# A change to a kernel

A Trainium2 kernel in raw Bass. Each change is traced through the code before it is run; then its result is given, and at the end why.

## The inputs

From the reference program:

~~~python
D_MODEL = 1024
BATCH = 1
SEQ = 512
DEPTH = 2
DA_HEADS = 4
DA_QK = 64
DA_V = 2 * DA_QK
DA_WIDTH = DA_HEADS * DA_V
ROPE_DIM = DA_QK // 4
ROPE_THETA = 500000.0
Q_BLOCK = 128
SC_WIDTH = 256
SC_CONV = 3
S5_WIDTH = 256
S5_GROUP = 16
S5_GROUPS = S5_WIDTH // S5_GROUP
S5_STATE = 64
M2_HEADS = 4
M2_HEAD_DIM = 64
M2_WIDTH = M2_HEADS * M2_HEAD_DIM
M2_GROUPS = 2
M2_STATE = 128
M2_CONV = 4
M2_CHUNK = 128
M2_XBC = M2_WIDTH + 2 * M2_GROUPS * M2_STATE
D_MIX = DA_WIDTH + SC_WIDTH + S5_WIDTH + M2_WIDTH
OFF_Q = 0
OFF_K = OFF_Q + DA_WIDTH
OFF_V = OFF_K + DA_WIDTH
OFF_SC = OFF_V + DA_WIDTH
OFF_S5 = OFF_SC + 3 * SC_WIDTH
OFF_M2Z = OFF_S5 + S5_WIDTH
OFF_M2XBC = OFF_M2Z + M2_WIDTH
OFF_M2DT = OFF_M2XBC + M2_XBC
D_PROJ = OFF_M2DT + M2_HEADS
D_FF = 2816
FFN_CONV = 3
EPS = 1e-6
kernel_name = "hybrid_parallel_heads_diffattn_shortconv_s5_ssd"
~~~

The reference program's inputs, by name, type and shape:

~~~text
x: float32 [1, 512, 1024]
ln1_g: float32 [2, 1024]
w_in: float32 [2, 1024, 3588]
qk_norm_g: float32 [2, 2, 64]
da_lambda: float32 [2, 4, 64]
subln_g: float32 [2, 128]
sc_conv_w: float32 [2, 3, 256]
s5_lam_re: float32 [2, 16, 64]
s5_lam_im: float32 [2, 16, 64]
s5_log_dt: float32 [2, 16]
s5_b_re: float32 [2, 16, 64, 16]
s5_b_im: float32 [2, 16, 64, 16]
s5_c_re: float32 [2, 16, 16, 64]
s5_c_im: float32 [2, 16, 16, 64]
s5_d: float32 [2, 256]
s5_w_glu: float32 [2, 256, 256]
s5_b_glu: float32 [2, 256]
m2_conv_w: float32 [2, 4, 768]
m2_conv_b: float32 [2, 768]
m2_dt_bias: float32 [2, 4]
m2_a_log: float32 [2, 4]
m2_d: float32 [2, 4]
m2_norm_g: float32 [2, 256]
w_out: float32 [2, 1280, 1024]
ln2_g: float32 [2, 1024]
ffn_w_gate: float32 [2, 1024, 2816]
ffn_w_up: float32 [2, 1024, 2816]
ffn_conv_w: float32 [2, 3, 2816]
ffn_w_down: float32 [2, 2816, 1024]
~~~

## The kernel

This version passes the check below. Parts that the changes do not touch are left out, as marked.

~~~python
from contextlib import ExitStack
import numpy as np
import concourse.bass as bass
from concourse import mybir
F32 = mybir.dt.float32
F32R = mybir.dt.float32r
BF16 = mybir.dt.bfloat16
ALU = mybir.AluOpType
ACT = mybir.ActivationFunctionType
AX = mybir.AxisListType.X
L = 2
D, T, P = 1024, 512, 128
KD = D // P
NQ = T // P
HEADS, QK = 4, 64
ROPE = 16
THETA = 500000.0
SJ, SH = 8, 32
M2H, M2P = 4, 64
FF, FHALF = 22, 11
MIXA, MIXB, MIXC, MIXD = 0, 4, 6, 8
MIXED = 10
# ... lines 23 to 28 stand in the diff
NIN = 28
FINE, COARSE = 32, 16
NT = FINE + COARSE
NEG = -1e30
INV2PI = float(np.float32(1 / (2 * np.pi)))
ROUND = float(1.5 * 2**23)
C1 = 6.28125
C2 = float(np.float32(np.round((2 * np.pi - C1) * 2**21) / 2**21))
C3 = float(np.float32(2 * np.pi - C1 - C2))
PI_CAP = 3.1415925
CONSTS, _o = {}, 0
for _name, _n in [("ident", P), ("ones", P), ("tri", P), ("perm", P), ("block", P), ("cap", P), ("eps", 1)]:
    CONSTS[_name] = slice(_o, _o + _n)
    _o += _n
NCONST = _o
PARAMS, _o = {}, 0
for _name, _n in [("g1", KD), ("g2", KD), ("qkg", 2), ("subg", 1), ("oneml", 1), ("scw", 6),
# ... lines 46 to 49 left out
NPAR = _o
PRE, _o = {}, 0
for _name, _n in [("dal", 4 * QK), ("lre", SJ), ("lim", SJ), ("ldt", SJ), ("linit", 1), ("steps", NT),
                  ("mask", P)]:
    PRE[_name] = slice(_o, _o + _n)
    _o += _n
NPRE = _o
def build(nc, A):
    with ExitStack() as ctx:
        arena_end = [0]
        def sb(name, shape, dt=F32, at=None):
# ... lines 61 to 67 left out
        def sem(name):
            return ctx.enter_context(nc.semaphore(name))
# ... lines 70 to 86 left out
        pad = sb("pad", [P, 2, 4 + T])
        G = sb("G", [P, 6, T])
        rbc = sb("rbc", [P, T])
        ssum = sb("ssum", [P, T])
        sA, sB, sC, sD = [sb(f"s5{n}", [P, T], at=offsets["mh"] + i * T * 4) for i, n in enumerate("abcd")]
        sE, rotc, rots, s5t = [sb(f"s5{n}", [P, T], at=offsets["ml"] + i * T * 4) for i, n in enumerate("efgh")]
# ... lines 93 to 96 left out
        def early(name, shape, dt=F32):
# ... lines 98 to 100 left out
        pre = early("pre", [P, L, NPRE])
        ph0, kk0, lo0 = [early(n, [P, L * SJ, NT]) for n in ("phase", "turns", "phase_low")]
        lprod = early("lprod", [P, 2, QK])
        lam2 = early("lam2", [P, L, 2])
        s8 = early("s8", [P, 16, L, SJ])
        thh = early("thh", [P, L * SJ], F32R)
# ... lines 107 to 109 left out
        factors = sb("factors", [P, 2, L, SJ])
# ... lines 111 to 115 left out
        rot = sb("rot", [P, L, 2, SJ, NT])
        rho_all = sb("rho_all", [P, L, SJ])
        permg = sb("permg", [P, 2, P])
        par_all = sb("par_all", [P, L, NPAR])
        cst = sb("cst", [P, NCONST])
        rotary = sb("rotary", [P, 2, T])
        cbf = sb("cbf", [P, 2, P], BF16)
# ... lines 123 to 129 left out
        ident, ones, tri, perm, block1, cap = [
            cst[:, CONSTS[k]] for k in ("ident", "ones", "tri", "perm", "block", "cap")]
        cosT, sinT = rotary[:, 0, :], rotary[:, 1, :]
        eps = cst[:, CONSTS["eps"]]
        adt = s16[:, 3, :]
        dve_bank = [sem(f"dve_bank{b}") for b in range(8)]
        act_bank = [sem(f"act_bank{b}") for b in range(8)]
        dve_free = [sem(f"dve_free{b}") for b in range(8)]
        act_free = [sem(f"act_free{b}") for b in range(8)]
# ... lines 139 to 151 stand in the diff
            sem(n) for n in ("wdt_ready", "dt_ready", "dt_abs", "dt_exp", "adt_ready")]
        conv_out, xbc_silu, decay_go, decay_exp, z_silu = [
            sem(n) for n in ("conv_out", "xbc_silu", "decay_go", "decay_exp", "z_silu")]
        xbt_ready, logs_ready, m2_exp, mix_ready, mix_read = [
            sem(n) for n in ("xbt_ready", "logs_ready", "m2_exp", "mix_ready", "mix_read")]
        yz_ready, m2sq_ready, m2_rms = sem("yz_ready"), sem("m2sq_ready"), sem("m2_rms")
        tab_full, tab_free, cf_ready = sem("tab_full"), sem("tab_free"), sem("cf_ready")
        s5w_ready, s5w_read, s5im_ready, s5x_ready, s5x_read, s5_summed, y_ready, gelu_done, glu_full = [
            sem(n) for n in ("s5w_ready", "s5w_read", "s5im_ready", "s5x_ready", "s5x_read", "s5_summed",
                             "y_ready", "gelu_done", "glu_full")]
        em_full, em_high, mixed_ready = sem("em_full"), sem("em_high"), sem("mixed_ready")
        sqk_ready, qk_rms, qk_done, v_ready = [sem(n) for n in ("sqk_ready", "qk_rms", "qk_done", "v_ready")]
        exp_go, exp_done, probs_ready, probs_turned = [
            sem(n) for n in ("exp_go", "exp_done", "probs_ready", "probs_turned")]
        head_copied, osq_ready, head_ln, onorm_done = [
            sem(n) for n in ("head_copied", "osq_ready", "head_ln", "onorm_done")]
        g_ready, g_silu, h_ready, h_high, hid_ready = [
            sem(n) for n in ("g_ready", "g_silu", "h_ready", "h_high", "hid_ready")]
# ... lines 170 to 175 left out
        def chain(own):
            at = [0]
            def step(i):
                i.then_inc(own, 1)
# ... lines 180 to 183 left out
        def unit_out_of(l, s):
            return l * (NIN + 4 * FHALF) + s + 1
        def par_of(l, name, i=0, n=1):
            return par_all[:, l, PARAMS[name][0] + i:PARAMS[name][0] + i + n]
        G_FIRST, G_IN, G_OE, G_OL, G_GU, G_DN = (A["w_first"], KD * P), (A["w_in"], KD * P), \
            (A["w_oe"], KEARLY * P), (A["w_ol"], HEADS * P), \
            (A["w_gu"], KD * P), (A["w_dn"], FHALF * P)
        UNITS = []
        for _l in range(L):
            UNITS += [(G_FIRST, _l, i) for i in range(2)] + [(G_IN, _l, i) for i in range(NIN - 2)]
            UNITS += [(G_OE, _l, i) for i in range(8)] + [(G_OL, _l, i) for i in range(8)]
            for _h in range(2):
                UNITS += [(G_GU, _l, _h * 2 * FHALF + i) for i in range(2 * FHALF)]
                UNITS += [(G_DN, _l, _h * 8 + i) for i in range(8)]
        COLS = [group[1] for group, _, _ in UNITS]
# ... lines 199 to 214 stand in the diff
                        flat = "p a b c -> p (a b c)" if name != "wglu" else "p a b -> p (a b)"
                        sp.dma_start(dst[:].rearrange(flat), A[name][l]).then_inc(mats_full, 16)
            for i in range(KD):
                sp.wait_ge(resid, L * 4 * KD - KD + i + 1)
                sp.dma_start(A["out"][:, i, :], x[:, i, :]).then_inc(out_done, 16)
            sp.wait_ge(out_done, 16 * KD)
        @blk.gpsimd
        def _(pool):
            nth = counter()
            own, owned = chain(pool_own)
            tt = nc.gpsimd.tensor_tensor
            unit = iter(range(len(UNITS)))
            temp_free = []
            def low():
                g = next(unit)
                p, cols = g % 2, COLS[g]
                pool.wait_ge(wh_full, g + 1)
                if g >= 2:
# ... lines 233 to 260 stand in the diff
                if j:
                    pool.wait_ge(s5_summed, l * SJ + j)
                tt(s5im[:, :], sB[:, :], sn, ALU.mult)
                pool.wait_ge(*temp_free.pop())
                tt(s5t[:, :], sD[:, :], cs, ALU.mult).then_inc(s5w_read, 1)
                pool.wait_ge(s5w_read, l * SJ + j + 1)
                tt(s5im[:, :], s5im[:, :], s5t[:, :], ALU.add).then_inc(s5im_ready, 1)
                temp_free.append((s5im_ready, l * SJ + j + 1))
            def output_matrix(l):
                cs = [P, SJ, SH]
                c_re, c_im = [cmat[:, l, i].rearrange("p (b c) -> p b c", b=SJ) for i in range(2)]
                f_re, f_im = [factors[:, i, l].unsqueeze(2).broadcast_to(cs) for i in range(2)]
                t = [G[:, 2 + i // 2, (i % 2) * SJ * SH:(i % 2 + 1) * SJ * SH].rearrange("p (a b) -> p a b", a=SJ)
                     for i in range(4)]
                tt(t[0], c_re, f_re, ALU.mult)
                own(tt(t[1], c_im, f_im, ALU.mult))
                tt(t[2], c_re, f_im, ALU.mult)
                own(tt(t[3], c_im, f_re, ALU.mult))
                pool.wait_ge(pool_own, owned())
                tt(cf[:, 0], t[0], t[1], ALU.add)
                tt(cf[:, 1], t[2], t[3], ALU.subtract).then_inc(cf_ready, 1)
            for l in range(L):
# ... lines 283 to 291 stand in the diff
                s5_imaginary(l, SJ - 1)
                for _ in range(16 + 2 * (2 * FHALF + 8)):
                    low()
        @blk.tensor
        def _(pe):
# ... lines 297 to 300 left out
            number = iter(range(len(UNITS)))
# ... lines 302 to 305 left out
            def unit(p, K, hi, lo, out, ready=None):
# ... lines 307 to 310 left out
                parts = [range(K)] if ready is None else [range(K - 1), [K - 1]]
                for part, ks in enumerate(parts):
                    for k in ks:
                        if ready is not None:
                            pe.wait_ge(ready, nth(ready))
                        mm(bank[p][:, :], wh[:, p, k * P:(k + 1) * P], lo[:, k, :], start=(k == 0), stop=False)
# ... lines 317 to 320 left out
                    if part == 0:
                        pe.wait_ge(wl_full, g + 1)
                    for k in ks:
                        w = mm(bank[p][:, :], wl[:, p, k * P:(k + 1) * P], hi[:, k, :], start=False, stop=(k == K - 1))
                w.then_inc(unit_done, 1)
            def units(n, K, hi, lo, out, ready=None):
# ... lines 327 to 332 stand in the diff
            def dt_rows():
                pe.wait_ge(wdt_ready, nth(wdt_ready))
                claim(5, dve_free[5])
                for n, (a, b) in enumerate(((wdth, xl), (wdth, xh), (wdtl, xh))):
# ... lines 337 to 340 left out
            def dt_turn():
                pe.wait_ge(dve_free[5], raised(dve_free[5], 0))
                claim(5, dve_free[5])
                for t in range(NQ):
                    w = nc.tensor.transpose(bank[5][:, t * M2H:(t + 1) * M2H], G[0:M2H, 5, t * P:(t + 1) * P],
                                            ident[0:M2H, 0:M2H])
                w.then_inc(dve_bank[5], 1)
            def s5_in(l, j):
                if j == 0:
                    pe.wait_ge(unit_out, unit_out_of(l, 1))
# ... lines 351 to 427 left out
            def qk_mean(t):
# ... lines 429 to 432 left out
                mm(bank[5][:, :], permg[:, t % 2, :], G[:, t % 2, :], start=True, stop=True).then_inc(dve_bank[5], 1)
# ... lines 434 to 439 left out
            def scores(n):
                h, q = n // NQ, n % NQ
                for c in range(2):
# ... lines 443 to 449 left out
                    mm(bank[b][:, last], cbf[:, 0, :], cbf[:, 1, :], start=False, stop=True).then_inc(dve_bank[b], 1)
            def turn(n):
                pe.wait_ge(probs_ready, nth(probs_ready))
                claim(4, probs_turned)
                for k in range(n % NQ + 1):
                    w = nc.tensor.transpose(bank[4][:, k * P:(k + 1) * P], G[:, 2 * (n % 2), k * P:(k + 1) * P], ident)
# ... lines 456 to 463 left out
                           G[:, 4 + n % 2, k * P:(k + 1) * P], start=(k == 0), stop=(k == q))
                if q == NQ - 1:
                    w.then_inc(dve_bank[5], 1)
            def head_sum(b):
# ... lines 468 to 480 stand in the diff
                        dt_turn()
                    if s == 6:
                        m2_sums()
                    if s == 7:
# ... lines 485 to 554 left out
                units(2 * FHALF - 2, KD, xh, xl, unit_out)
                units(8, FHALF, mh, ml, resid, hid_ready)
                units(2 * FHALF, KD, xh, xl, unit_out)
                units(8, FHALF, mh, ml, resid, hid_ready)
        @blk.scalar
        def _(act):
            fn = nc.scalar.activation
            nth = counter()
            unit = iter(range(len(UNITS)))
            normed = iter(range(KD * (2 * L)))
            def prep(n=1):
                for _ in range(n):
                    g = next(unit)
                    p, cols = g % 2, COLS[g]
                    act.wait_ge(raw_full[p], 16 * (g // 2 + 1))
                    if g >= 2:
                        act.wait_ge(wh_free, g - 1)
                    fn(wh[:, p, 0:cols], raw[:, p, 0:cols], ACT.Copy).then_inc(wh_full, 1)
            def norm_tile(l, k, gain, arrived=None):
# ... lines 574 to 581 stand in the diff
                fn(G[:, p, :], x[:, k, :], ACT.Square).then_inc(sq_full, 1)
            logged = counter()
            def rsqrt_mean(out, b, n, done):
                fn(out, bank[b][:, :], ACT.Ln, scale=1.0 / n, bias=eps).then_inc(act_free[b], 1)
                act.wait_ge(act_free[b], logged(act_free[b]))
                fn(out, out, ACT.Exp, scale=-0.5).then_inc(done, 1)
            def rms():
                act.wait_ge(act_bank[7], nth(act_bank[7]))
                rsqrt_mean(rbc[:, :], 7, D, rms_ready)
# ... lines 591 to 619 stand in the diff
                    fn(m2buf[h % 2][1], bank[4][:, :], ACT.Exp).then_inc(m2_exp, 1)
                def m2_square(i):
                    act.wait_ge(yz_ready, nth(yz_ready))
                    fn(xbc[:, 2 + i, :], xbc[:, i, :], ACT.Square).then_inc(m2sq_ready, 1)
                def qk_square(t):
                    act.wait_ge(unit_out, unit_out_of(l, 16 + t))
                    fn(G[:, 2, :], G[:, t % 2, :], ACT.Square).then_inc(sqk_ready, 1)
                def gelu(i):
                    act.wait_ge(y_ready, nth(y_ready))
                    fn(u[:, i, :], u[:, i, :], ACT.Gelu_apprx_tanh).then_inc(gelu_done, 1)
                def v_copy(h):
# ... lines 631 to 638 stand in the diff
                    if 2 <= s <= 7:
                        act.wait_ge(conv_out, nth(conv_out))
                        fn(xbc[:, s - 2, :], G[:, s % 2, :], ACT.Silu).then_inc(xbc_silu, 1)
                    if s == 6:
                        act.wait_ge(decay_go, nth(decay_go))
                        fn(s16[:, 6, :], s16[:, 6, :], ACT.Exp)
                        fn(s16[:, 7, :], s16[:, 5, :], ACT.Exp).then_inc(decay_exp, 1)
                    if 8 <= s <= 9:
                        act.wait_ge(unit_out, unit_out_of(l, s))
                        fn(z[:, s - 8, :], z[:, s - 8, :], ACT.Silu).then_inc(z_silu, 1)
# ... lines 649 to 680 left out
                def head_square():
                    act.wait_ge(head_copied, nth(head_copied))
                    fn(pad[:, 0, 4:4 + T], ssum[:, :], ACT.Square).then_inc(osq_ready, 1)
                def head_log(b):
                    act.wait_ge(act_bank[b], nth(act_bank[b]))
                    fn(rbc[:, :], bank[b][:, :], ACT.Ln, scale=1.0 / P, bias=eps).then_inc(head_ln, 1)
                def head_rms(h):
                    act.wait_ge(head_ln, l * HEADS + h + 1)
                    fn(rbc[:, :], rbc[:, :], ACT.Exp, scale=-0.5).then_inc(onorm_done, 1)
# ... lines 690 to 692 left out
                for n in range(STEPS):
# ... lines 694 to 699 left out
                    fn(G[:, 4 + n % 2, 0:w], bank[4][:, 0:w], ACT.Copy).then_inc(probs_turned, 1)
                    if n == 0:
                        for i, gate in enumerate((sA, sB)):
                            act.wait_ge(act_bank[i], nth(act_bank[i]))
                            fn(gate[:, :], bank[i][:, :], ACT.Sigmoid, bias=par_of(l, "bglu", i)).then_inc(glu_full, 1)
# ... lines 705 to 728 left out
                def ffn_tile(i, first):
# ... lines 730 to 732 left out
                    fn(G[:, 1, :], G[:, 0, :], ACT.Silu).then_inc(g_silu, 1)
                    prep()
                    act.wait_ge(h_ready, nth(h_ready))
                    fn(mh[:, i, :], G[:, 3, :], ACT.Copy).then_inc(h_high, 1)
# ... lines 737 to 744 left out
                        norm_tile(l + 1, k, "g1")
# ... lines 746 to 749 left out
        def _(dve):
            nth = counter()
            own, owned = chain(dve_own)
            tt, ts, stt = nc.vector.tensor_tensor, nc.vector.tensor_scalar, nc.vector.scalar_tensor_tensor
            copy = nc.vector.tensor_copy
            MUL, ADD, SUB = ALU.mult, ALU.add, ALU.subtract
            outs, sums = counter(), counter()
            freed = counter()
            def flat(ap):
                return ap.rearrange("p a b -> p (a b)")
            def after(i):
                own(i)
                dve.wait_ge(dve_own, owned())
            def norm_tile(l, k, gain, summed):
                dve.wait_ge(xh_full, nth(xh_full))
                stt(xl[:, k, :], x[:, k, :], par_of(l, gain, k), xh[:, k, :].bitcast(F32), MUL, SUB).then_inc(xk_ready, 1)
                dve.wait_ge(sq_full, nth(sq_full))
                if k:
                    dve.wait_ge(sq_free, summed - 1)
                tt(ssum[:, :], ssum[:, :], G[:, k % 2, :], ADD).then_inc(sq_free, 1)
            def scaled(out, p):
                dve.wait_ge(unit_done, nth(unit_done))
                tt(out, bank[p][:, :], rbc[:, :], MUL).then_inc(unit_out, 1)
                return outs(unit_out)
            def taps(out, p, weights, bias=None):
                n = len(weights)
                if bias is None:
                    after(ts(out, pad[:, p, 4:4 + T], weights[n - 1], None, MUL))
                else:
                    after(ts(out, pad[:, p, 4:4 + T], weights[n - 1], bias, MUL, ADD))
                for k in range(1, n - 1):
                    after(stt(out, pad[:, p, 4 - k:4 - k + T], weights[n - 1 - k], out, MUL, ADD))
                return stt(out, pad[:, p, 5 - n:5 - n + T], weights[0], out, MUL, ADD)
            def emit_low(tile, buf):
                dve.wait_ge(em_high, nth(em_high))
                tt(ml[:, tile, :], buf, mh[:, tile, :].bitcast(F32), SUB).then_inc(mixed_ready, 1)
            def residual(o, p):
                dve.wait_ge(unit_done, nth(unit_done))
                tt(x[:, o, :], x[:, o, :], bank[p][:, :], ADD).then_inc(resid, 1)
            def finish_x(l, gain):
                after(nc.vector.memset(ssum[:, :], 0.0))
                residual(0, 0)
                for k in range(KD - 1):
# ... lines 793 to 806 stand in the diff
                freed(dve_free[5])
            def m2_dt(l):
                a, e = [s16[:, i, :] for i in (0, 1)]
                by_head = [P, NQ, M2H]
                dve.wait_ge(dve_bank[5], nth(dve_bank[5]))
                tt(a.rearrange("p (a b) -> p a b", a=NQ), bank[5][:, 0:16].rearrange("p (a b) -> p a b", a=NQ),
                   par_of(l, "dtb", 0, M2H).unsqueeze(1).broadcast_to(by_head), ADD).then_inc(dve_free[5], 1)
                dve.wait_ge(dve_free[5], freed(dve_free[5]))
                stt(e, a, -1.0, a, MUL, ALU.max).then_inc(dt_abs, 1)
                own(ts(a, a, 0.0, None, ALU.max))
            def m2_log():
                e, s, sq, rec = [s16[:, i, :] for i in (1, 2, 9, 11)]
                dve.wait_ge(dt_exp, nth(dt_exp))
                after(ts(rec, e, 2.0, None, ADD))
                after(nc.vector.reciprocal(rec, rec))
                after(tt(s, e, rec, MUL))
                own(tt(sq, s, s, MUL))
            def m2_series():
                sq, q = [s16[:, i, :] for i in (9, 10)]
                dve.wait_ge(dve_own, owned())
                after(ts(q, sq, 1.0 / 17, None, MUL))
                for c in (15, 13, 11, 9, 7, 5, 3):
                    after(stt(q, q, 1.0 / c, sq, ADD, MUL))
            def m2_steps():
                a, s, q = [s16[:, i, :] for i in (0, 2, 10)]
                by_head = [P, NQ, M2H]
                dve.wait_ge(dve_own, owned())
                after(stt(q, q, 1.0, s, ADD, MUL))
# ... lines 835 to 850 stand in the diff
                copy(dt, pre[:, :, PRE["ldt"]])
                for l in range(L):
                    dal = pre[:, l, PRE["dal"]].rearrange("p (a b c) -> p a b c", a=2, b=2)
# ... lines 854 to 859 stand in the diff
                own(nc.vector.reciprocal(inv, m2))
                dve.wait_ge(setup_exp_done, 1)
                tt(th, lim, dt, MUL)
# ... lines 863 to 880 stand in the diff
                    after(ts(F, r, 1.0 / 5, 1.0, MUL, ADD))
                    for n in (4, 3, 2):
                        after(tt(F, F, r, MUL))
                        after(ts(F, F, 1.0 / n, 1.0, MUL, ADD))
                    own(tt(F, F, r, MUL))
                elif part <= 5:
                    for _ in range(2):
                        dve.wait_ge(dve_own, owned())
                        own(stt(F, F, 2.0, F, ADD, MUL))
            def s5_values():
                dve.wait_ge(dve_own, owned())
                ts(rho_all[:, :, :], F, 1.0, None, ADD)
                after(tt(lo, kk, kk, MUL))
                lo4 = lo0[:].rearrange("p (l j) n -> p l j n", l=L)
                for l in range(L):
                    w = ts(rot[:, l, 0], lo4[:, l], -2.0, 1.0, MUL, ADD)
                after(w)
                tt(nre, F, rot[:, :, 0, :, 1], MUL)
                after(stt(nim, F, 1.0, rot[:, :, 1, :, 1], ADD, MUL))
                after(stt(nre, lo4[:, :, :, 1], -2.0, nre, MUL, ADD))
                tt(a, nre, lre, MUL)
                tt(b, nim, lim, MUL)
                tt(c, nim, lre, MUL)
                after(tt(d, nre, lim, MUL))
# ... lines 905 to 911 stand in the diff
                cs, sn = [t[:, :] for t in tab[j % 2]]
                dve.wait_ge(tab_full, nth(tab_full))
                dve.wait_ge(dve_bank[2], nth(dve_bank[2]))
                dve.wait_ge(dve_bank[3], nth(dve_bank[3]))
                if l or j:
                    dve.wait_ge(s5x_ready, l * SJ + j)
                if j:
                    dve.wait_ge(s5w_read, l * SJ + j)
                tt(a5, bank[2][:, :], cs, MUL)
                own(tt(b5, bank[3][:, :], sn, MUL))
                tt(c5, bank[3][:, :], cs, MUL).then_inc(dve_free[3], 1)
                tt(d5, bank[2][:, :], sn, MUL).then_inc(dve_free[2], 1)
                dve.wait_ge(dve_own, owned())
                own(tt(a5, a5, b5, ADD))
                dve.wait_ge(dve_free[2], freed(dve_free[2]))
                own(tt(c5, c5, d5, SUB))
                decay = rho_all[:, l, j:j + 1].broadcast_to([P, T])
                dve.wait_ge(dve_own, owned() - 1)
                nc.vector.tensor_tensor_scan(b5, decay, a5, 0.0, MUL, ADD)
                dve.wait_ge(dve_own, owned())
                nc.vector.tensor_tensor_scan(d5, decay, c5, 0.0, MUL, ADD).then_inc(s5w_ready, 1)
            def s5_back(l, j):
                cs, sn = [t[:, :] for t in tab[j % 2]]
                dve.wait_ge(s5w_ready, l * SJ + j + 1)
                tt(a5, b5, cs, MUL)
                w = tt(c5, d5, sn, MUL)
                if j < SJ - 2:
                    w.then_inc(tab_free, 1)
                    dve.wait_ge(tab_free, l * (SJ - 2) + j + 1)
                else:
                    after(w)
                if j:
                    dve.wait_ge(s5x_read, l * SJ + j)
                tt(e5, a5, c5, SUB).then_inc(s5x_ready, 1)
            def s5_finish(l, i):
                dve.wait_ge(s5_summed, l * SJ + 4 * (i + 1))
                stt(u[:, i, :], u[:, i, :], par_of(l, "s5d", i), bank[6][:, :], MUL, ADD).then_inc(y_ready, 1)
            def m2_sums():
                dve.wait_ge(dve_bank[7], nth(dve_bank[7]))
                copy(flat(s16[:, 4:6, :]), bank[7][:, 0:32]).then_inc(dve_free[7], 1)
                dve.wait_ge(dve_free[7], freed(dve_free[7]))
                tt(s16[:, 6, :], s16[:, 5, :], s16[:, 4, :], SUB).then_inc(decay_go, 1)
            hs = [P, M2H, M2P]
            def m2_turned(t):
# ... lines 956 to 965 left out
                if t < NQ - 1:
                    dve.wait_ge(dve_own, owned())
                    tt(xds[:, t], xdt, s16[:, 6, hc].unsqueeze(2).broadcast_to(hs), MUL).then_inc(xbt_ready, 1)
            def m2_state(t):
# ... lines 970 to 975 left out
                else:
                    cd = s16[:, 7, t * M2H:(t + 1) * M2H].unsqueeze(2).broadcast_to(hs)
                    after(tt(hst[:, t], hst[:, t - 1], cd, MUL))
                    tt(hst[:, t], hst[:, t], st, ADD).then_inc(dve_free[5], 1)
# ... lines 980 to 1003 left out
            def m2_pair(l, i):
                dve.wait_ge(mix_read, l * M2H + 2 * i + 2)
                stt(xbc[:, i, :], xbc[:, i, :], par_of(l, "m2d", i), bank[5][:, :], MUL, ADD).then_inc(dve_free[5], 1)
# ... lines 1007 to 1010 left out
            def sc_product(i):
                n = scaled(pad[:, i, 4:4 + T], i)
                dve.wait_ge(unit_out, n)
                after(tt(pad[:, i, 4:4 + T], pad[:, i, 4:4 + T], G[:, 4 + i, :], MUL))
            def sc_conv(l, i):
                dve.wait_ge(dve_own, owned())
                own(taps(G[:, 4 + i, :], i, [par_of(l, "scw", 3 * i + k) for k in range(3)]))
            def sc_gate(i):
                n = scaled(G[:, 0, :], i)
                dve.wait_ge(unit_out, n)
# ... lines 1021 to 1037 left out
            def combine(l, n):
# ... lines 1039 to 1042 left out
                stt(G[:, 2 * s, 0:w], G[:, 2 * s, 0:w], soft[:, s, 4:5], G[:, 2 * s + 1, 0:w],
                    MUL, ADD).then_inc(probs_ready, 1)
            def head_out(l, h):
# ... lines 1046 to 1048 left out
                copy(ssum[:, :], bank[5][:, :]).then_inc(head_copied, 1)
            def head_emit(l, h):
                dve.wait_ge(onorm_done, nth(onorm_done))
                stt(ssum[:, :], ssum[:, :], par_of(l, "subg"), rbc[:, :], MUL, MUL).then_inc(em_full, 1)
                emit_low(MIXA + h, ssum[:, :])
            def ffn_tile(l, half, i):
                n = scaled(pad[:, 0, 4:4 + T], 0)
                w0 = half * FHALF * 3
                dve.wait_ge(unit_out, n)
                taps(G[:, 0, :], 0, [par_of(l, "ffw", i * 3 + (w0 + k)) for k in range(3)]).then_inc(g_ready, 1)
                n = scaled(G[:, 2, :], 1)
                dve.wait_ge(g_silu, nth(g_silu))
                dve.wait_ge(unit_out, n)
# ... lines 1062 to 1085 stand in the diff
                    scaled(u[:, i, :], i)
                dt_scaled()
                for s in range(2, NIN):
                    if 2 <= s <= 7:
                        n = scaled(pad[:, s % 2, 4:4 + T], s % 2)
# ... lines 1091 to 1095 left out
                            m2_series()
                        if s >= 4:
                            dve.wait_ge(xbc_silu, 6 * l + s - 3)
                        dve.wait_ge(unit_out, n)
                        taps(G[:, s % 2, :], s % 2, [par_of(l, "m2w", 4 * (s - 2) + k) for k in range(4)],
# ... lines 1101 to 1112 stand in the diff
                        m2_turned(2)
                        m2_turned(3)
                    if s == 9:
                        m2_logs(l, 0)
# ... lines 1117 to 1196 left out
                    ffn_tile(l, 0, i)
                for o in range(KD):
                    residual(o, o % 2)
                for i in range(FHALF):
# ... lines 1201 to 1206 stand in the diff
                        residual(o, o % 2)
def constants():
    c = np.zeros((P, NCONST), np.float32)
    r = np.arange(P)
    c[:, CONSTS["ident"]] = np.eye(P)
    c[:, CONSTS["ones"]] = 1
    c[:, CONSTS["tri"]] = r[:, None] <= r[None, :]
    perm, cos, sin = np.zeros((P, P)), np.ones((P, T)), np.zeros((P, T))
    inv = (1.0 / (THETA ** (np.arange(0, ROPE, 2, dtype=np.float32) / ROPE))).astype(np.float32)
    ang = np.arange(T, dtype=np.float32)[:, None] * inv[None, :]
    half = ROPE // 2
    for b in range(2):
        for i in range(half):
            lo, hi = b * QK + i, b * QK + half + i
            perm[hi, lo], perm[lo, hi] = -1, 1
            cos[lo], cos[hi] = np.cos(ang[:, i]), np.cos(ang[:, i])
            sin[lo], sin[hi] = np.sin(ang[:, i]), np.sin(ang[:, i])
    c[:, CONSTS["perm"]] = perm
# ... lines 1225 to 1228 left out
def layout(inp):
# ... lines 1230 to 1235 left out
    sc, s5, z, xbc, dt = 1536, 2304, 2560, 2816, 3584
# ... lines 1237 to 1244 left out
    par = np.zeros((P, L, NPAR), np.float32)
# ... lines 1246 to 1250 left out
    put("g1", tiled(inp["ln1_g"]))
    put("g2", tiled(inp["ln2_g"]))
    put("qkg", np.tile(inp["qk_norm_g"], (1, 1, 2)).transpose(0, 2, 1))
# ... lines 1254 to 1269 left out
    pre = np.zeros((P, L, NPRE), np.float32)
# ... lines 1271 to 1280 left out
    for ci, (bn, cn) in enumerate((("s5_b_re", "s5_c_re"), ("s5_b_im", "s5_c_im"))):
        bb = inp[bn].reshape(L, 2, 4, 2, 64, 16)
        cc = inp[cn].reshape(L, SJ, 2, 16, 64)
# ... lines 1284 to 1295 left out
def kernel(**inputs):
# ... lines 1297 to 1301 left out
    A = {k[3:]: nc.dram_tensor(k, a.shape, mybir.dt.from_np(a.dtype), kind="ExternalInput").ap()
         for k, a in arrays.items()}
    A["out"] = nc.dram_tensor("out_x", (P, KD, T), F32, kind="ExternalOutput").ap()
# ... lines 1305 to 1307 left out
~~~

## The check

Each version is built for the chip and then run in the instruction-level simulator with its race detector on. The run must end, and the outputs must be finite and agree with the reference within bounds. A version can fail by a data race, a semaphore race, a deadlock, NaN or inf, wrong values, a read of memory that it has not written, or a refusal by the build. The simulator fills memory that was never written with NaN and refuses most reads of bytes that still belong to an earlier tile.

## Change 1, to the kernel above

~~~diff
--- before.py
+++ after.py
@@ -23,6 +23,7 @@
 KEARLY = MIXED - HEADS
 STEPS = HEADS * NQ
 TABLE_AT = [2, 5, 14, 16, 18, 20, 22, 24]
+FIRST_TABLES = {8: (0, (0,)), 9: (0, (1,)), 11: (1, (0,)), 12: (1, (1,))}
 BESIDE = [3, 5, 7, 9, 11, STEPS - 1]
 HEAD_BANK = [1, 1, 0, 6]
 EPS = 1e-6
@@ -139,13 +140,13 @@
         unit_done, unit_out, resid = sem("unit_done"), sem("unit_out"), sem("resid")
         raw_full = [sem(f"raw_full{p}") for p in range(2)]
         wh_full, wh_free, wl_full = sem("wh_full"), sem("wh_free"), sem("wl_full")
-        x_loaded = [sem("x_loaded_first"), sem("x_loaded_last")]
+        x_loaded = [sem(f"x_loaded{k}") for k in range(KD)]
         pre_loaded, par_loaded, cst_loaded, late_loaded = [
             sem(n) for n in ("pre_loaded", "par_loaded", "cst_loaded", "late_loaded")]
         mats_full, out_done = sem("mats_full"), sem("out_done")
         dve_own, pool_own = sem("dve_own"), sem("pool_own")
-        par_ready, setup_exp, setup_exp_done, phase_ready, phase_sin = [
-            sem(n) for n in ("par_ready", "setup_exp", "setup_exp_done", "phase_ready", "phase_sin")]
+        par_ready, s5_ready, setup_exp, setup_exp_done, phase_ready, phase_sin = [
+            sem(n) for n in ("par_ready", "s5_ready", "setup_exp", "setup_exp_done", "phase_ready", "phase_sin")]
         xh_full, sq_full, sq_free, xk_ready, rms_ready = [
             sem(n) for n in ("xh_full", "sq_full", "sq_free", "xk_ready", "rms_ready")]
         wdt_ready, dt_ready, dt_abs, dt_exp, adt_ready = [
@@ -199,16 +200,23 @@
         blk = ctx.enter_context(nc.Block())
         @blk.sync
         def _(sp):
-            sp.dma_start(pre[:, :, :], A["pre"]).then_inc(pre_loaded, 16)
-            sp.dma_start(par_all[:, :, :], A["par"]).then_inc(par_loaded, 16)
-            sp.dma_start(cst[:, :], A["cst"]).then_inc(cst_loaded, 16)
-            for i in range(KD):
-                sp.dma_start(x[:, i, :], A["x"][:, i, :]).then_inc(x_loaded[i // (KD // 2)], 16)
-            for g, ((src, cols), l, i) in enumerate(UNITS):
+            def weights(g):
+                (src, cols), l, i = UNITS[g]
                 if g >= 2:
                     sp.wait_ge(wl_full, g - 1)
                 sp.dma_start(raw[:, g % 2, 0:cols], src[l, i]).then_inc(raw_full[g % 2], 16)
-                if g % (len(UNITS) // L) == 1:
+            sp.dma_start(par_all[:, :, :], A["par"]).then_inc(par_loaded, 16)
+            for i in range(KD):
+                sp.dma_start(x[:, i, :], A["x"][:, i, :]).then_inc(x_loaded[i], 16)
+                if i == 2:
+                    weights(0)
+            sp.dma_start(cst[:, :], A["cst"]).then_inc(cst_loaded, 16)
+            weights(1)
+            sp.dma_start(pre[:, :, :], A["pre"]).then_inc(pre_loaded, 16)
+            for g in range(2, len(UNITS)):
+                weights(g)
+                if g % (len(UNITS) // L) == 2:
+                    l = g // (len(UNITS) // L)
                     if l:
                         sp.wait_ge(glu_full, 2 * l)
                     for dst, name in ((bmat, "bmat"), (wglu, "wglu")):
@@ -233,28 +241,31 @@
                     pool.wait_ge(unit_done, g - 1)
                 tt(wl[:, p, 0:cols], raw[:, p, 0:cols], wh[:, p, 0:cols].bitcast(F32),
                    ALU.subtract).then_inc(wl_full, 1)
-            def table(l, j):
-                if j < 2:
-                    pool.wait_ge(unit_out, unit_out_of(l, 0))
-                else:
-                    pool.wait_ge(tab_free, l * (SJ - 2) + j - 1)
+            def table(l, j, halves=(0, 1)):
                 shape = [P, COARSE, FINE]
                 cc, sc = [rot[:, l, i, j, FINE:NT].unsqueeze(2).broadcast_to(shape) for i in range(2)]
                 cfn, sfn = [rot[:, l, i, j, 0:FINE].unsqueeze(1).broadcast_to(shape) for i in range(2)]
                 cos, sin = [t[:, :] for t in tab[j % 2]]
                 cos3, sin3, t3 = [t.rearrange("p (a b) -> p a b", a=COARSE) for t in (cos, sin, s5t[:, :])]
-                tt(cos3, cc, cfn, ALU.mult)
-                if temp_free:
+                if 0 in halves:
+                    if j < 2:
+                        pool.wait_ge(unit_out, unit_out_of(l, 0))
+                    else:
+                        pool.wait_ge(tab_free, l * (SJ - 2) + j - 1)
+                    tt(cos3, cc, cfn, ALU.mult)
+                    if temp_free:
+                        pool.wait_ge(*temp_free.pop())
+                    own(tt(t3, sc, sfn, ALU.mult))
+                    pool.wait_ge(pool_own, owned())
+                    own(tt(cos, cos, s5t[:, :], ALU.subtract))
+                    temp_free.append((pool_own, owned()))
+                if 1 in halves:
+                    tt(sin3, sc, cfn, ALU.mult)
                     pool.wait_ge(*temp_free.pop())
-                own(tt(t3, sc, sfn, ALU.mult))
-                pool.wait_ge(pool_own, owned())
-                own(tt(cos, cos, s5t[:, :], ALU.subtract))
-                tt(sin3, sc, cfn, ALU.mult)
-                pool.wait_ge(pool_own, owned())
-                own(tt(t3, cc, sfn, ALU.mult))
-                pool.wait_ge(pool_own, owned())
-                tt(sin, sin, s5t[:, :], ALU.add).then_inc(tab_full, 1)
-                temp_free.append((tab_full, l * SJ + j + 1))
+                    own(tt(t3, cc, sfn, ALU.mult))
+                    pool.wait_ge(pool_own, owned())
+                    tt(sin, sin, s5t[:, :], ALU.add).then_inc(tab_full, 1)
+                    temp_free.append((tab_full, l * SJ + j + 1))
             def s5_imaginary(l, j):
                 cs, sn = [t[:, :] for t in tab[j % 2]]
                 pool.wait_ge(s5w_ready, nth(s5w_ready))
@@ -283,9 +294,14 @@
                 low()
                 for s in range(NIN - 1):
                     low()
-                    if s == 3:
+                    if s == (3 if l else 7):
+                        if l == 0:
+                            pool.wait_ge(s5_ready, 1)
+                            pool.wait_ge(late_loaded, 32)
                         output_matrix(l)
-                    if s in TABLE_AT:
+                    if l == 0 and s in FIRST_TABLES:
+                        table(l, *FIRST_TABLES[s])
+                    elif s in TABLE_AT and (l or s >= 14):
                         table(l, TABLE_AT.index(s))
                     if s == 11 or s == 15 or s >= 17 and s % 2:
                         s5_imaginary(l, 0 if s == 11 else (s - 13) // 2)
@@ -327,6 +343,7 @@
                 for i in range(n):
                     unit(i % 2, K, hi, lo, out, ready if i == 0 else None)
             def rms_sum():
+                pe.wait_ge(cst_loaded, 16)
                 pe.wait_ge(sq_free, nth(sq_free, KD))
                 claim(7, act_free[7])
                 mm(bank[7][:, :], ones, ssum[:, :], start=True, stop=True).then_inc(act_bank[7], 1)
@@ -468,13 +485,13 @@
                 pe.wait_ge(osq_ready, nth(osq_ready))
                 claim(b, head_ln)
                 mm(bank[b][:, :], ones, pad[:, 0, 4:4 + T], start=True, stop=True).then_inc(act_bank[b], 1)
-            pe.wait_ge(par_ready, 1)
             early_hi, early_lo = mh[:, MIXB:MIXED, :], ml[:, MIXB:MIXED, :]
             for l in range(L):
                 unit(0, KD, xh, xl, unit_out, xk_ready)
                 rms_sum()
                 unit(1, KD, xh, xl, unit_out)
                 dt_rows()
+                pe.wait_ge(par_ready, 1)
                 for s in range(2, NIN):
                     unit(s % 2, KD, xh, xl, unit_out)
                     if s == 2:
@@ -574,8 +591,8 @@
                 n, p = next(normed), k % 2
                 if arrived is None:
                     act.wait_ge(resid, nth(resid))
-                elif k % (KD // 2) == 0:
-                    act.wait_ge(*arrived[2 * k // KD])
+                else:
+                    act.wait_ge(arrived[k], 16)
                 fn(xh[:, k, :], x[:, k, :], ACT.Copy, scale=par_of(l, gain, k)).then_inc(xh_full, 1)
                 if n >= 2:
                     act.wait_ge(sq_free, n - 1)
@@ -591,29 +608,22 @@
             def emit(tile, buf):
                 act.wait_ge(em_full, nth(em_full))
                 fn(mh[:, tile, :], buf, ACT.Copy).then_inc(em_high, 1)
-            act.wait_ge(setup_exp, 1)
-            fn(s8[:, 0], s8[:, 0], ACT.Exp)
-            fn(lam2[:, :, :], lam2[:, :, :], ACT.Exp).then_inc(setup_exp_done, 1)
+            act.wait_ge(par_loaded, 16)
+            for k in range(KD):
+                norm_tile(0, k, "g1", x_loaded)
+                if k in (2, KD - 1):
+                    prep()
             act.dma_start(rotary[:, :, :], A["rotary"]).then_inc(late_loaded, 16)
             act.dma_start(cmat[:, :, :, :], A["cmat"]).then_inc(late_loaded, 16)
-            act.wait_ge(par_ready, 1)
-            x_in = [(x_loaded[i], 8 * KD) for i in range(2)]
-            norm_tile(0, 0, "g1", x_in)
-            prep()
-            norm_tile(0, 1, "g1", x_in)
-            prep()
-            for k in range(2, KD):
-                norm_tile(0, k, "g1", x_in)
-            act.wait_ge(phase_ready, 1)
             for l in range(L):
-                fn(rot[:, l, 1].rearrange("p a b -> p (a b)"),
-                   ph0[:, l * SJ:(l + 1) * SJ, :].rearrange("p a b -> p (a b)"), ACT.Sin)
-            fn(kk0[:].rearrange("p a b -> p (a b)"), ph0[:].rearrange("p a b -> p (a b)"), ACT.Sin,
-               scale=0.5).then_inc(phase_sin, 1)
-            for l in range(L):
+                if l:
+                    prep()
+                rms()
                 fn(s16[:, 8, 0:M2H], par_of(l, "alog", 0, M2H), ACT.Exp)
-                prep()
-                rms()
+                if l == 0:
+                    act.wait_ge(setup_exp, 1)
+                    fn(s8[:, 0], s8[:, 0], ACT.Exp)
+                    fn(lam2[:, :, :], lam2[:, :, :], ACT.Exp).then_inc(setup_exp_done, 1)
                 def m2_head(h):
                     act.wait_ge(logs_ready, nth(logs_ready))
                     fn(m2buf[h % 2][0], m2buf[h % 2][0], ACT.Exp)
@@ -631,8 +641,18 @@
                     act.wait_ge(act_bank[4], nth(act_bank[4]))
                     fn(v[:, :, h * P:(h + 1) * P], bank[4][:, :].rearrange("p (t c) -> p t c", t=NQ),
                        ACT.Copy).then_inc(v_ready, 1)
+                def phase_tables():
+                    act.wait_ge(phase_ready, 1)
+                    for i in range(L):
+                        fn(rot[:, i, 1].rearrange("p a b -> p (a b)"),
+                           ph0[:, i * SJ:(i + 1) * SJ, :].rearrange("p a b -> p (a b)"), ACT.Sin)
+                    fn(kk0[:].rearrange("p a b -> p (a b)"), ph0[:].rearrange("p a b -> p (a b)"), ACT.Sin,
+                       scale=0.5).then_inc(phase_sin, 1)
                 for s in range(1, NIN):
-                    prep()
+                    if l or s > 1:
+                        prep()
+                    if l == 0 and s == 6:
+                        phase_tables()
                     if s == 2:
                         act.wait_ge(dt_abs, nth(dt_abs))
                         fn(s16[:, 1, :], s16[:, 1, :], ACT.Exp, scale=-1.0).then_inc(dt_exp, 1)
@@ -793,14 +813,15 @@
                     residual(k + 1, 1 - k % 2)
                     norm_tile(l, k, gain, sums(sq_free))
                 norm_tile(l, KD - 1, gain, sums(sq_free))
+            def turn_matrices(l):
+                for i in range(2):
+                    ts(permg[:, i, :], perm, par_of(l, "qkg", i), None, MUL)
             def parameters(l):
                 w = par_of(l, "wdt", 0, KD * M2H)
                 copy(flat(wdth[:]), w)
                 ts(par_of(l, "subg"), par_of(l, "subg"), par_of(l, "oneml"), None, MUL)
                 after(ts(par_of(l, "qkg"), par_of(l, "qkg"), QK ** -0.5, None, MUL))
                 tt(flat(wdtl[:]), w, flat(wdth[:]).bitcast(F32), SUB).then_inc(wdt_ready, 1)
-                for i in range(2):
-                    ts(permg[:, i, :], perm, par_of(l, "qkg", i), None, MUL)
             def dt_scaled():
                 dve.wait_ge(dve_bank[5], nth(dve_bank[5]))
                 tt(G[0:M2H, 5, :], bank[5][0:M2H, :], rbc[0:M2H, :], MUL).then_inc(dve_free[5], 1)
@@ -835,16 +856,12 @@
                 after(stt(a, q, 2.0, a, MUL, ADD))
                 stt(adt.rearrange("p (a b) -> p a b", a=NQ), a.rearrange("p (a b) -> p a b", a=NQ), -1.0,
                     s16[:, 8, 0:M2H].unsqueeze(1).broadcast_to(by_head), MUL, MUL).then_inc(adt_ready, 1)
-            def reduced(ph, extra, k):
-                if extra is not None:
-                    after(tt(k, ph, extra, ADD))
-                after(ts(k, ph if extra is None else k, INV2PI, ROUND, MUL, ADD))
+            def reduced(ph, k):
+                after(ts(k, ph, INV2PI, ROUND, MUL, ADD))
                 after(ts(k, k, ROUND, None, SUB))
                 for c in (C1, C2, C3):
                     after(stt(ph, k, -c, ph, MUL, ADD))
-                if extra is not None:
-                    after(tt(ph, ph, extra, ADD))
-            dt, r, F, _, th, thl, nre, nim, m2, inv, a, b, c, d, k = [s8[:, i] for i in range(15)]
+            dt, r, F, _, th, thl, nre, nim, m2, inv, a, b, c, d, kt = [s8[:, i] for i in range(15)]
             lre, lim = pre[:, :, PRE["lre"]], pre[:, :, PRE["lim"]]
             ph, kk, lo = [flat(t[:]) for t in (ph0, kk0, lo0)]
             def s5_angles():
@@ -854,6 +871,7 @@
                     after(tt(lprod[:, :, :], dal[:, :, 0, :], dal[:, :, 1, :], MUL))
                     w = nc.vector.tensor_reduce(lam2[:, l, :], lprod[:, :, :], AX, ADD)
                     after(w) if l + 1 < L else w.then_inc(setup_exp, 1)
+            def s5_rates():
                 tt(m2, lre, lre, MUL)
                 after(tt(a, lim, lim, MUL))
                 after(tt(m2, m2, a, ADD))
@@ -863,18 +881,27 @@
                 tt(r, lre, dt, MUL)
                 after(tt(mlam_all[:, :], lam2[:, :, 1], lam2[:, :, 0], SUB))
                 after(tt(mlam_all[:, :], mlam_all[:, :], pre[:, :, PRE["linit"]].rearrange("p a b -> p (a b)"), SUB))
-                reduced(th, None, k)
-            def s5_phases():
-                th_flat = th.rearrange("p a b -> p (a b)")
-                thl_flat = thl.rearrange("p a b -> p (a b)")
-                after(copy(thh[:, :], th_flat))
-                after(tt(thl_flat, th_flat, thh[:, :].bitcast(F32), SUB))
+                reduced(th, kt)
+            def s5_phases(part):
                 shape = [P, L * SJ, NT]
-                st3 = pre[:, 0, PRE["steps"]].unsqueeze(1).broadcast_to(shape)
-                tt(ph0[:, :, :], thh[:, :].bitcast(F32).unsqueeze(2).broadcast_to(shape), st3, MUL)
-                after(tt(lo0[:, :, :], thl_flat.unsqueeze(2).broadcast_to(shape), st3, MUL))
-                reduced(ph, lo, kk)
-                ts(ph, ph, PI_CAP, -PI_CAP, ALU.min, ALU.max).then_inc(phase_ready, 1)
+                if part == 0:
+                    th_flat, thl_flat = flat(th), flat(thl)
+                    after(copy(thh[:, :], th_flat))
+                    after(tt(thl_flat, th_flat, thh[:, :].bitcast(F32), SUB))
+                    st3 = pre[:, 0, PRE["steps"]].unsqueeze(1).broadcast_to(shape)
+                    tt(ph0[:, :, :], thh[:, :].bitcast(F32).unsqueeze(2).broadcast_to(shape), st3, MUL)
+                    own(tt(lo0[:, :, :], thl_flat.unsqueeze(2).broadcast_to(shape), st3, MUL))
+                elif part == 1:
+                    dve.wait_ge(dve_own, owned())
+                    after(tt(kk, ph, lo, ADD))
+                    after(ts(kk, kk, INV2PI, ROUND, MUL, ADD))
+                    own(ts(kk, kk, ROUND, None, SUB))
+                elif part == 2:
+                    dve.wait_ge(dve_own, owned())
+                    for c in (C1, C2, C3):
+                        after(stt(ph, kk, -c, ph, MUL, ADD))
+                    after(tt(ph, ph, lo, ADD))
+                    ts(ph, ph, PI_CAP, -PI_CAP, ALU.min, ALU.max).then_inc(phase_ready, 1)
             def s5_decay(part):
                 if part == 0:
                     after(ts(r, r, -100.0, 1.0 / 1024, ALU.max, MUL))
@@ -905,7 +932,7 @@
                 tt(a, a, b, ADD)
                 after(tt(c, d, c, SUB))
                 tt(factors[:, 0], a, inv, MUL)
-                after(tt(factors[:, 1], c, inv, MUL))
+                tt(factors[:, 1], c, inv, MUL).then_inc(s5_ready, 1)
                 dve.wait_ge(late_loaded, 32)
             a5, b5, c5, d5, e5 = [t[:, :] for t in (sA, sB, sC, sD, sE)]
             def s5_scan(l, j):
@@ -1062,24 +1089,19 @@
                 tt(G[:, 3, :], G[:, 1, :], G[:, 2, :], MUL).then_inc(h_ready, 1)
                 dve.wait_ge(h_high, nth(h_high))
                 tt(ml[:, i, :], G[:, 3, :], mh[:, i, :].bitcast(F32), SUB).then_inc(hid_ready, 1)
-            own(nc.vector.memset(pad[:, :, :], 0.0))
-            dve.wait_ge(pre_loaded, 16)
-            s5_angles()
-            dve.wait_ge(cst_loaded, 16)
-            copy(cbf[:, 0, :], ident)
-            copy(cbf[:, 1, :], pre[:, 0, PRE["mask"]])
+            nc.vector.memset(pad[:, :, :], 0.0)
+            own(nc.vector.memset(ssum[:, :], 0.0))
             dve.wait_ge(par_loaded, 16)
             parameters(0)
-            nc.vector.memset(ssum[:, :], 0.0).then_inc(par_ready, 1)
-            dve.wait_ge(par_ready, 1)
+            dve.wait_ge(dve_own, owned())
             for k in range(KD):
-                if k % (KD // 2) == 0:
-                    dve.wait_ge(x_loaded[2 * k // KD], 8 * KD)
                 norm_tile(0, k, "g1", sums(sq_free))
-                s5_decay(k)
-            s5_phases()
-            dve.wait_ge(phase_sin, 1)
-            s5_values()
+            dve.wait_ge(cst_loaded, 16)
+            turn_matrices(0)
+            copy(cbf[:, 0, :], ident)
+            dve.wait_ge(pre_loaded, 16)
+            copy(cbf[:, 1, :], pre[:, 0, PRE["mask"]]).then_inc(par_ready, 1)
+            s5_angles()
             for l in range(L):
                 dve.wait_ge(rms_ready, 2 * l + 1)
                 for i in range(2):
@@ -1101,12 +1123,25 @@
                              par_of(l, "m2b", s - 2)).then_inc(conv_out, 1)
                     if s == 4:
                         m2_steps()
+                    if l == 0:
+                        if s == 2:
+                            s5_rates()
+                        if 3 <= s <= 5:
+                            s5_phases(s - 3)
+                        if s == 3:
+                            s5_decay(0)
+                        if s == 6:
+                            for part in range(1, 6):
+                                s5_decay(part)
                     if s == 6:
                         m2_sums()
                     if s == 7:
                         dve.wait_ge(decay_exp, nth(decay_exp))
                         m2_turned(0)
                         m2_turned(1)
+                    if l == 0 and s == 7:
+                        dve.wait_ge(phase_sin, 1)
+                        s5_values()
                     if 8 <= s <= 9:
                         scaled(z[:, s - 8, :], s % 2)
                     if s == 8:
@@ -1201,6 +1236,7 @@
                     ffn_tile(l, 1, i)
                 if l + 1 < L:
                     parameters(l + 1)
+                    turn_matrices(l + 1)
                     finish_x(l + 1, "g1")
                 else:
                     for o in range(KD):
~~~

### Trace

1. Hunks in order.
 - `FIRST_TABLES` is added, splitting tables 0 and 1 of layer 0 into halves.
 - `x_loaded` becomes eight semaphores, and `s5_ready` is new.
 - The sync queue loads in a new order, with `weights(g)` as a helper and the matrices loaded after unit 2 of a layer.
 - `table` gets `halves`, touching tab, s5t, `pool_own`, `tab_full` and `temp_free`.
 - Pool: `output_matrix` moves to s=7 in layer 0 behind `s5_ready` and `late_loaded`.
 - PE: `rms_sum` waits `cst_loaded`, and the `par_ready` wait moves after `dt_rows()`.
 - ACT: `norm_tile` waits per x tile. The prologue, the calls of `prep`, the setup exponentials and the sines all move.
 - DVE: `turn_matrices` is split out, `reduced` loses an argument, and rates, phases, decay and values move into layer 0's s=2..7.
 - DVE: `s5_ready` is raised on `factors[:, 1]`, and `turn_matrices(l + 1)` is called for the next layer.

2. x loads. Each tile DMA does `.then_inc(x_loaded[i], 16)`, and ACT does `act.wait_ge(arrived[k], 16)`. One DMA per semaphore means 16 is its full count. DVE reads `x[:, k, :]` only after `xh_full`, which ACT raises after its own wait. The order closes.

3. Weights. For g=0 and 1 no wait is issued. For g=2, `wl_full` 1 is awaited, and g=3 awaits 2, as before. Unit 0 is loaded after x tile 2, and ACT's first `prep` comes after tile 2. Sync does not wait on anything before it, so no cycle begins here. For l=1 the matrices come after g=106 instead of 105 and still behind `glu_full` 2.

4. DVE start. Is `ssum` zero before the first accumulate? `own(nc.vector.memset(ssum[:, :], 0.0))` is followed by `dve.wait_ge(dve_own, owned())` before the tiles. ACT reads gain g1 after `par_loaded`, while `parameters(0)` changes subg and qkg, which are other columns. `turn_matrices(0)` needs cst and the scaled qkg. `cst_loaded` is awaited and the qkg update was wrapped in `after`. PE awaits `par_ready`, raised on the later cbf copy, before any reader of permg or cbf in the s loop. `ones` in `rms_sum` has its own `cst_loaded` wait.

5. S5 setup. `s5_angles` raises `setup_exp`. ACT consumes it after `rms()`, and DVE issued it before waiting `rms_ready`, so neither blocks the other. `s5_rates` at s=2 keeps `dve.wait_ge(setup_exp_done, 1)` before `tt(th, lim, dt, MUL)`. Phase parts run at s=3, 4 and 5, each opening with a `dve_own` wait or an `after`. `phase_ready` rises at s=5, and ACT takes it at s=6. `phase_sin` is awaited at s=7 before `s5_values`. The placement of the `early` buffers is in lines left out, so their lifetime against `m2_turned` cannot be judged.

6. Tables. Layer 0, s=7: Pool waits `s5_ready`, issued after rot and both factors, so rot and factors are complete. Pool at s=7 has issued the low part of unit 8, so DVE's unit 7 does not need Pool to move. s=8: cos half of table 0, `temp_free` empty, then entry `(pool_own, n)`. s=9: sin half pops it, and `tab_full` becomes 1. s=11: cos half of table 1 pops `(tab_full, 1)`, then `s5_imaginary(0, 0)` pops the new pool_own entry. s=12: sin half pops `(s5im_ready, 1)`, and `tab_full` is 2. One entry exists at every pop. At s=14, `TABLE_AT.index(14)` is 2, so tables 2 to 7 follow. Old entries at s=2 and 5 are suppressed by `l or s >= 14`. The s5t chain is ordered.

7. Number of weight preparations on ACT. Each `prep` takes one `g = next(unit)` and raises `wh_full` once. UNITS holds 28+16+2*(22+8)=104 per layer, 208 in all. Pool's `low` waits `wh_full, g + 1`, so unit 207 needs 208 increments. `next(unit)` has no default, so the passing version must have made exactly 208 calls.

8. Old visible calls outside the unchanged code: two in the prologue (after tiles 0 and 1), one per layer before `rms()`, and 27 per layer in `for s in range(1, NIN)`. That is 2+2*(1+27)=58. The unchanged remainder therefore supplies 150.

9. New visible calls: `if k in (2, KD - 1): prep()` gives two. Layer 0: `if l: prep()` gives none, and `if l or s > 1: prep()` gives 26. Layer 1: 1+27=28. The total is 2+26+28=56. Is a call added elsewhere in the diff to make up the difference? The ACT hunks add only these, and the remaining ACT lines, `ffn_tile`'s `prep()` included, are untouched. The sum is 56+150=206.

10. Trips. Old layer 0 at s=1 prepared g=3, and in general g=s+2. New layer 0 at s=2 prepares g=2, at s=27 g=27, so the lead of two is gone. Layer 1 restarts with g two lower than before at every s. Within the input loop this still feeds unit s before its waits: s=2 prepares 2 before `dt_abs`, and s=8 prepares 8 before its z tile. After the loop the unchanged calls carry the same deficit of two. Some calls sit in lines left out, but a fixed number of them cannot cover it. Depending on where they stand against ACT's waits, the queue could stick even earlier, in a feed-forward tile whose unit is not yet prepared.

11. Follow it to the end. After the last call `wh_full` is 206. Pool at g=206 waits for 207, and PE's unit 206 cannot get its operands. DVE's `residual` waits `unit_done` 207, `resid` never reaches `L * 4 * KD`=64, and sync's last output waits never pass. Nothing else increments `wh_full`.

12. Remaining places: `turn_matrices(l + 1)` follows an `after` on qkg and is same-queue. `mm` on permg in layer 1 comes after later DVE signals. No further fault is visible there.

13. Weighing. The riskiest memory change, rot and factors consumed by Pool, closes on `pool.wait_ge(s5_ready, 1)`. The missing two preparations follow from arithmetic on every schedule, unless an unseen line adapts its count. The forecast is a run that never ends, with engines waiting for `wh_full` in layer 1 at the latest.

Verdict before the run: it deadlocks (chance of passing: 15 in 100).

### Result

The version deadlocked.

~~~text
DeadlockException: Deadlock detected!
simulate(): machine quiescent with 18 timeline(s) still parked — deadlock:
  core 0 I-10464: parked on SemWait { wait: SyncWait { sync_type: semaphore, id: 132, ant_name: Some("unit_done"), wait_mode: sem_ge_imm, wait_value: Some(29), wait_reg: None }, receive_overhead_ns: 7 }
  core 0 I-180: parked on SemWait { wait: SyncWait { sync_type: semaphore, id: 139, ant_name: Some("wl_full"), wait_mode: sem_ge_imm, wait_value: Some(29), wait_reg: None }, receive_overhead_ns: 0 }
  core 0 I-2593: parked on SemWait { wait: SyncWait { sync_type: semaphore, id: 137, ant_name: Some("wh_full"), wait_mode: sem_ge_imm, wait_value: Some(29), wait_reg: None }, receive_overhead_ns: 12 }
[cut]
~~~

## Trying a fix

Step 9 found the fault: layer 0 lacks two `prep` calls. Step 10's earlier stop is the one seen: 2 + 26 calls end at `wh_full` 28, so Pool wants 29 for unit 28, `unit_done` 29 never comes, and `wl_full` 29 holds sync's unit 30. The message is cut.

~~~diff
--- before.py
+++ after.py
@@ -625,4 +625,5 @@
                     fn(s8[:, 0], s8[:, 0], ACT.Exp)
                     fn(lam2[:, :, :], lam2[:, :, :], ACT.Exp).then_inc(setup_exp_done, 1)
+                    prep(2)
                 def m2_head(h):
                     act.wait_ge(logs_ready, nth(logs_ready))
~~~

`prep(2)` prepares units 2 and 3 after `rms()`, so s=2 takes unit 4 and the total returns to 208. It needs `wh_free` 1 and 2, likely raised by PE in units 0 and 1, neither of which needs ACT's later work. At s=7 Pool has split unit 8 before its `s5_ready` wait, so the restored lead closes no cycle there. The main risk is a race or wrong value past unit 28, which the stopped run never reached. Chance of passing: 83 in 100.

The patched version passed the check.

The pass confirms that the two missing calls were the fault and that the race and wrong values feared past unit 28 do not show; it does not time the patch, and the patched version was not run on a chip. The patch cures: `prep(2)` supplies units 2 and 3 and keeps the guards `if l:` and `if l or s > 1:` and every move of the change. That `wh_free` comes from PE remains a guess at left-out lines, marked "likely".

## Why change 1 failed

A wait is met only if its increments are issued. The rule comes from the code: each `prep()` takes one unit and raises `wh_full` once, and `low()` raises `wl_full` only after its own wait for `wh_full`. Before the change, 30 calls up to the end of layer 0's input loop kept two units ready beyond it. With 28 calls, nothing is ready for unit 28 when ACT leaves the loop. The 29th call does stand in ACT's queue, in unchanged code that is partly left out; that it stands behind a wait which needs unit 28 is inferred from the stop, because the cut message does not show ACT's wait. A chip would hang too, since such a circle of waits does not depend on timing.

The trace in hindsight. The forecast was right. Steps 8 and 9 decided it, and step 10 named the lost lead of two and the possibility of sticking earlier, which is what happened.

Step 11 is false where it says "After the last call `wh_full` is 206": the run stopped in layer 0, before unit 28, not at g=206. The waits for `wh_full` 207 and `unit_done` 207 in that step were therefore not reached; the waits seen are for 29. Step 10 guessed "in a feed-forward tile" for an early stop; unit 28 is the first `G_OE` unit.

Step 7 took the 208 calls from the passing kernel, and 150 of them come from unchanged code that is partly left out (one `prep()` in `ffn_tile` is printed, its callers are not). The patched version restores exactly two, which supports the difference. Step 5 left the lifetime of the `early` buffers open; the patched version keeps that code and passes.

To carry over. When a change moves or conditions calls that each consume one item of a shared sequence and raise a semaphore, recount the calls for each layer and compare how far the producer is ahead when it leaves the loop, not only the grand total.
